# A change to a kernel

A Trainium2 kernel in raw Bass. Each change is traced through the code before it is run; then its result is given, and at the end why.

## The inputs

From the reference program:

~~~python
D_MODEL = 1024
BATCH = 1
SEQ = 512
DEPTH = 1
DEC_BATCH = 8
DEC_SEQ = 4
PAST_LEN = 2048
PAGE_SIZE = 128
ATT_HEADS = 8
ATT_KV_HEADS = 2
ATT_HEAD_DIM = 64
ATT_GROUP = ATT_HEADS // ATT_KV_HEADS
WINDOW = 128
ROPE_THETA = 10000.0
DN_HEADS = 4
DN_HEAD_DIM = 128
CONV_WIDTH = 4
DN_CHUNK = 64
MEM_LEN = 256
X_HEADS = 4
X_HEAD_DIM = D_MODEL // X_HEADS
N_KEYS = 128
N_EXPERTS = N_KEYS * N_KEYS
PEER_HEADS = 8
PEER_QDIM = 256
PEER_TOPK = 16
PEER_BLOCK = 128
LN_EPS = 1e-5
RMS_EPS = 1e-6
NEG_INF = -1e30
DEEPNORM_ALPHA = (2 * DEPTH) ** 0.25
DEEPNORM_BETA = (8 * DEPTH) ** -0.25
ATT_Q = ATT_HEADS * ATT_HEAD_DIM
ATT_KV = ATT_KV_HEADS * ATT_HEAD_DIM
DN_W = DN_HEADS * DN_HEAD_DIM
MIX_WIDTH = ATT_Q + DN_W
CONV_CH = 3 * DN_W
IN_SIZES = (ATT_Q, ATT_KV, ATT_KV, CONV_CH, DN_HEADS, DN_HEADS, DN_W)
IN_SPLITS = tuple(int(s) for s in np.cumsum(IN_SIZES)[:-1])
kernel_name = 'hymba_swa_gdn_peer_step'
~~~

The reference program's inputs, by name, type and shape:

~~~text
x_prompt: float32 [1, 512, 1024]
x_sample: float32 [8, 4, 1024]
cache_swa_k: float32 [1, 8, 128, 2, 64]
cache_swa_v: float32 [1, 8, 128, 2, 64]
state_dn: float32 [1, 8, 4, 128, 128]
state_dn_conv: float32 [1, 8, 3, 1536]
cache_mem_k: float32 [1, 8, 256, 4, 256]
cache_mem_v: float32 [1, 8, 256, 4, 256]
mem_prompt: float32 [1, 256, 1024]
w_in: float32 [1, 1024, 2824]
w_conv: float32 [1, 4, 1536]
dn_a_log: float32 [1, 4]
dn_dt_bias: float32 [1, 4]
dn_norm_g: float32 [1, 128]
attn_sinks: float32 [1, 8]
w_o: float32 [1, 1024, 1024]
ln1_g: float32 [1, 1024]
ln1_b: float32 [1, 1024]
w_cq: float32 [1, 1024, 1024]
w_ck: float32 [1, 1024, 1024]
w_cv: float32 [1, 1024, 1024]
w_co: float32 [1, 1024, 1024]
ln2_g: float32 [1, 1024]
ln2_b: float32 [1, 1024]
w_pq: float32 [1, 1024, 8, 256]
peer_keys1: float32 [1, 128, 128]
peer_keys2: float32 [1, 128, 128]
peer_u: float32 [1, 16384, 1024]
peer_v: float32 [1, 16384, 1024]
ln3_g: float32 [1, 1024]
ln3_b: float32 [1, 1024]
~~~

## The kernel

This version passes the check below. Parts that the changes do not touch are left out, as marked.

~~~python
from contextlib import ExitStack
import concourse.bass as bass
from concourse import mybir
F32 = mybir.dt.float32
F32R = mybir.dt.float32r
U32 = mybir.dt.uint32
ALU = mybir.AluOpType
ACT = mybir.ActivationFunctionType
AX = mybir.AxisListType.X
P = 128
D = 1024
KD = D // P
SEQ = 512
NB, NL = 8, 4
SAMP = NB * NL
TOK = SEQ + SAMP
# ... lines 17 to 24 left out
NK = 128
# ... lines 26 to 57 left out
A_XT = A_X + NT * D
A_FREE = A_XT + KD * TOK
# ... lines 60 to 104 left out
def words(c, at, *shape, rows=P):
    n = 1
    for s in shape:
        n *= s
    start = max(x for x in c.tensors if x <= at)
    v = c.tensors[start][0:rows, at - start:at - start + n]
    return shaped(v, *shape)
# ... lines 112 to 118 left out
def over(ap, axis, shape):
    return ap.unsqueeze(axis).broadcast_to(shape)
# ... lines 121 to 124 left out
HI, LO = 0, 1
QUADS = P // SAMP
def plain(ap):
    return ap.bitcast(F32)
def rounded(c, name, at, *shape):
    n = 1
    for s in shape:
        n *= s
    base = c.nc.lookup_mloc(c.tensors[0]).addr
    return shaped(c.nc.alloc_sbuf_tensor_at(name, [P, n], F32R, offset=base + 4 * at, align_bytes=16)[:, :], *shape)
def passes3(pe, out, weights, moving, start=True, stop=True):
    last = len(weights) - 1
    for k, (w, m) in enumerate(zip(weights, moving)):
        pe.matmul(out, w[HI], m[HI], start=start and k == 0, stop=False)
        pe.matmul(out, w[HI], m[LO], start=False, stop=False)
        ins = pe.matmul(out, w[LO], m[HI], start=False, stop=stop and k == last)
# ... lines 141 to 147 left out
A_HA = A_FREE
# ... lines 149 to 156 left out
A_RING = A_PXL + KD * TOK
W_RING = 3
PIECE = 2 * P
SLOT = KD * (PIECE + 8)
# ... lines 161 to 189 left out
def phase_project(c):
    nc, d = c.nc, c.dram
    xa = words(c, A_X, NT, D)
    xh, xl = rounded(c, "projected_x_high", A_XT, KD, TOK), rounded(c, "projected_x_low", A_PXL, KD, TOK)
# ... lines 194 to 199 left out
    raw = [words(c, A_RING + SLOT * i, SLOT) for i in range(W_RING)]
    low = [rounded(c, f"w_in_low{i}", A_RING + SLOT * i, SLOT) for i in range(W_RING)]
    high = [rounded(c, f"w_in_high{i}", A_RING + SLOT * (W_RING + i), SLOT) for i in range(W_RING)]
# ... lines 203 to 208 left out
    first = {item[1]: g for g, item in reversed(list(enumerate(plan)))}
    second = {p: next(g for g, item in enumerate(plan) if item[1] == p and g > first[p]) for p in range(len(PIECES))}
# ... lines 211 to 222 left out
    with nc.Block(no_gpsimd_drain=True) as block:
        @block.sync
        def _(sp):
# ... lines 226 to 228 left out
            def load_piece(p):
                c0, w = PIECES[p]
                sp.dma_start(piece(raw, p), d.w_in[0].rearrange("(k p) c -> p k c", p=P)[:, :, c0:c0 + w]).then_inc(piece_in[p % W_RING], 16)
# ... lines 232 to 254 left out
        def _(pe):
            pe.wait_ge(ident_in, 16)
            for g, item in enumerate(plan):
                if XG <= g - 8:
                    pe.wait_ge(evacuated, g - 7)
                elif g >= 8:
                    pe.wait_ge(x_lo, g - 7)
                kind, p = item[0], item[1]
                if p is not None and first[p] == g:
# ... lines 264 to 272 left out
                elif kind == "state":
# ... lines 274 to 276 left out
                elif kind == "conv":
# ... lines 278 to 281 left out
                elif kind == "turn":
# ... lines 283 to 286 left out
                elif kind == "new":
# ... lines 288 to 296 left out
        def _(act):
# ... lines 298 to 300 left out
            def split(p):
# ... lines 302 to 304 left out
                act.copy(piece(high, p), piece(raw, p)).then_inc(w_hi, 1)
            for g, item in enumerate(plan):
# ... lines 307 to 315 left out
                elif kind == "state":
                    act.copy(cw[:], src[:, 0:CCH * 28].rearrange("p (c j) -> p c j", j=28)).then_inc(evacuated, 1)
                    split(1)
                elif kind == "conv":
# ... lines 320 to 328 left out
                elif kind == "turn":
# ... lines 330 to 333 left out
                elif kind == "new":
                    q = item[2]
                    act.copy(nco[:, 512 * q:512 * q + 512], src[0:27]).then_inc(evacuated, 1)
                else:
# ... lines 338 to 344 left out
                    elif at > C_B:
# ... lines 346 to 354 left out
        def _(v):
            step = c.dve_step.on(v)
            def split(p):
                v.wait_ge(w_hi, p + 1)
                v.tensor_tensor(piece(low, p), piece(raw, p), plain(piece(high, p)), ALU.subtract).then_inc(w_lo, 1)
            v.memset(hc[:, :, 0:3], 0.0)
            v.memset(hd[:, 4, :], 0.0).then_inc(pads, 1)
            for g in range(XG):
# ... lines 363 to 365 left out
                v.tensor_tensor(xl[:, 4 * h:4 * h + 4, cols], bank(c, g % 8, 4 * r).rearrange("p (k t) -> p k t", k=4),
                                plain(xh[:, 4 * h:4 * h + 4, cols]), ALU.subtract).then_inc(x_lo, 1)
# ... lines 368 to 425 left out
assert W_SW1 + 224 <= A_NEWC and A_ROW + 108 <= A_FREE
# ... lines 427 to 430 left out
def phase_window(c):
# ... lines 432 to 449 left out
    memh, meml = rounded(c, "mem_high", A_MEMT, KD, MEM), rounded(c, "mem_low", A_XT, KD, MEM)
    w_mem = [words(c, a, KD, XD) for a in W_RAW]
    w_meml = [rounded(c, f"mem_weight_low{i}", a, KD, XD) for i, a in enumerate(W_RAW)]
    w_memh = [rounded(c, f"mem_weight_high{i}", a, KD, XD) for i, a in enumerate(W_HIGH)]
# ... lines 454 to 471 left out
    with nc.Block(no_gpsimd_drain=True) as block:
# ... lines 473 to 713 left out
        def _(v):
            step = c.dve_step.on(v)
            def keep_q(n, o, no):
                v.wait_ge(turned, no)
                v.tensor_copy(qt[:, 0:4, tile_cols(n)], bank(c, o).rearrange("p (j t) -> p j t", j=4)).then_inc(q_out, 1)
            def low_memory(i):
                v.wait_ge(mem_hi, i + 1)
                part = slice(4 * (i % 2), 4 * (i % 2) + 4), slice(P * (i // 2), P * (i // 2) + P)
                v.tensor_tensor(meml[:, *part], bank(c, 6 + i % 2).rearrange("p (k t) -> p k t", k=4), plain(memh[:, *part]), ALU.subtract).then_inc(mem_lo, 1)
            def split(i):
                v.wait_ge(w_hi, i + 1)
                v.tensor_tensor(w_meml[i % M_RING], w_mem[i % M_RING], plain(w_memh[i % 2]), ALU.subtract).then_inc(w_lo, 1)
# ... lines 726 to 835 left out
def phase_delta(c):
# ... lines 837 to 890 left out
    with nc.Block(no_gpsimd_drain=True) as block:
# ... lines 892 to 901 left out
        def _(pe):
# ... lines 903 to 945 left out
            def first(i):
# ... lines 947 to 972 left out
            for i in range(len(items) + 1):
                if i < len(items):
                    first(i)
# ... lines 976 to 1273 left out
M_G = A_FREE
# ... lines 1275 to 1303 left out
def phase_cross(c):
# ... lines 1305 to 1307 left out
    xh, xl = rounded(c, "x_high", A_XT, KD, TOK), rounded(c, "x_low", M_XL, KD, TOK)
    w_o = [words(c, M_WO + 2 * D * i, 2, D) for i in range(4)]
    w_oh, w_ol = ([rounded(c, f"w_o_{x}{i}", a + 2 * D * i, 2, D) for i in range(4)] for x, a in (("high", M_WOH), ("low", M_WO)))
    w_cq = [words(c, a, KD, 2 * P) for a in CQ_RAW]
    w_cql = [rounded(c, f"w_cq_low{i}", a, KD, 2 * P) for i, a in enumerate(CQ_RAW)]
    w_cqh = [rounded(c, f"w_cq_high{i}", a, KD, 2 * P) for i, a in enumerate(CQ_HIGH)]
    mkt, mv, mk = words(c, M_MKT, KD, MEM), words(c, M_MV, 2, D), words(c, M_CQ3, 2, D)
    w_co, w_coh, w_col = [None] * KD, [None] * KD, [None] * KD
    for k0, at, n in X_CO_LOW:
        raw, low = words(c, at, n, D), rounded(c, f"w_co_low{k0}", at, n, D)
        for k in range(n):
            w_co[k0 + k], w_col[k0 + k] = raw[:, k], low[:, k]
    for k0, at, n in X_CO_HIGH:
        high = rounded(c, f"w_co_high{k0}", at, n, D)
        for k in range(n):
            w_coh[k0 + k] = high[:, k]
    q, ol = words(c, X_Q, KD, TOK), rounded(c, "o_low", X_OL, KD, TOK)
# ... lines 1325 to 1347 left out
    k_in, v_in = [s(f"mem_k_in{i}") for i in range(2)], [s(f"mem_v_in{b}") for b in range(NB)]
# ... lines 1349 to 1363 left out
    with nc.Block(no_gpsimd_drain=True) as block:
        @block.sync
        def _(sp):
# ... lines 1367 to 1382 left out
            def load_values(b):
                sp.dma_start(vs[b % 6], d.cache_mem_v[0, b].rearrange("(m p) h c -> p m (h c)", p=P)).then_inc(v_in[b], 16)
# ... lines 1385 to 1410 left out
        def _(pe):
# ... lines 1412 to 1562 left out
            for b in range(NB):
                pe.wait_ge(v_in[b], 16)
# ... lines 1565 to 1584 left out
        def _(act):
            def keep_turned(sem, no, at, h, n, o):
                r = ROWS[n]
                act.wait_ge(sem, no + 1)
# ... lines 1589 to 1694 left out
        def _(v):
            step = c.dve_step.on(v)
            def low_turned(no, h, n, o):
                r = ROWS[n]
                v.wait_ge(x_hi, no + 1)
                cols = tile_cols(n)
                v.tensor_tensor(xl[:, 4 * h:4 * h + 4, cols], bank(c, o, 4 * r).rearrange("p (k t) -> p k t", k=4), plain(xh[:, 4 * h:4 * h + 4, cols]),
                                ALU.subtract).then_inc(x_lo, 1)
            v.wait_ge(x_hi, 1)
            v.tensor_tensor(xl[:, 0:4, SEQ:TOK], sample_mix, plain(xh[:, 0:4, SEQ:TOK]), ALU.subtract).then_inc(x_lo, 1)
            for j, (n, h) in enumerate(MIX_TURNS):
                low_turned(j + 1, h, n, j % 8)
            for p in range(4):
                v.wait_ge(wo_hi, p + 1)
                v.tensor_tensor(w_ol[p], w_o[p], plain(w_oh[p]), ALU.subtract).then_inc(wo_lo, 1)
# ... lines 1710 to 1717 left out
            def split_cq(p):
                v.wait_ge(cq_hi, p + 1)
                v.tensor_tensor(w_cql[p], w_cq[p], plain(w_cqh[p]), ALU.subtract).then_inc(cq_lo, 1)
# ... lines 1721 to 1761 left out
            def split_co(k):
                v.wait_ge(co_hi, k + 1)
                v.tensor_tensor(w_col[k], w_co[k], plain(w_coh[k]), ALU.subtract).then_inc(co_lo, 1)
# ... lines 1765 to 1783 left out
            for g in range(KD):
                v.wait_ge(o_hi, g + 1)
                v.tensor_tensor(ol[:, g, 0:SEQ], bank(c, g % 4), plain(xh[:, g, 0:SEQ]), ALU.subtract).then_inc(o_lo, 1)
# ... lines 1787 to 1802 left out
            v.tensor_tensor(ol[:, :, SEQ:TOK], bank(c, 4, KD * SAMP).rearrange("p (c t) -> p c t", c=KD), plain(xh[:, :, SEQ:TOK]),
# ... lines 1804 to 1810 left out
F_SC = A_FREE
# ... lines 1812 to 1818 left out
def phase_scores(c):
# ... lines 1820 to 1830 left out
    PAIRS = 3
    with nc.Block(no_gpsimd_drain=True) as block:
# ... lines 1833 to 1842 left out
        def _(pe):
# ... lines 1844 to 1848 left out
            def queries(h):
                pe.wait_ge(w_lo, h + 1)
                for i in range(4):
# ... lines 1852 to 1856 left out
                    ins = passes3(pe, bank(c, i, HALF), [[wr[:, h % 2, x, k, NK * ch:NK * ch + NK] for x in (HI, LO)] for k in range(KD)],
                                  [[xr[:, x, k, cols] for x in (HI, LO)] for k in range(KD)])
# ... lines 1859 to 1903 left out
        def _(v):
            for k in range(KD):
                v.wait_ge(x_hi, k + 1)
                v.tensor_tensor(xr[:, LO, k], xt[:, k], plain(xr[:, HI, k]), ALU.subtract).then_inc(x_lo, 1)
            def split(h):
                v.wait_ge(w_hi, h + 1)
                v.tensor_tensor(wr[:, h % 2, LO], w[:, h % 4], plain(wr[:, h % 2, HI]), ALU.subtract).then_inc(w_lo, 1)
# ... lines 1911 to 1922 left out
TG = 32
GT = 3
DN = SEQ - P
OCT = 8
BF16 = mybir.dt.bfloat16
DENSE = DN // P
NTG = DN // TG
# ... lines 1930 to 1933 left out
BEFORE = NQ - QT * NTG - 1
EACH = QG // (QT * UG)
PAIRS = PH * TOPK
PAIRS_EACH = PAIRS // QUADS
ROWSETS = PAIRS_EACH + PAIRS
# ... lines 1939 to 1944 left out
H_B = H_V + 3 * 256
H_K = H_B + 6 * 128
H_X = H_K + NT * 3 * 128
# ... lines 1948 to 1950 left out
H_C = H_G + 2 * UG * DN
H_RX = H_C + PH * WIDE
P_IDS = A_FREE - 2 * ROWSETS
P_HID = P_IDS + ROWSETS
assert H_RX + D <= P_IDS
F_GST = (F_SC, F_SC + NK * TG)
SEARCHED = A_FREE + 2 * KD * TOK + NT * 16 * NK + 4 * D + 6 * 4 * P + TOK
OUTPUTS = A_FREE + 4 * 4 * D + 4 * 4 * TOK
V_FIRST = A_FREE + 2 * KD * TOK
GATES_FIRST = SEARCHED + H_V - F_SC_END
F_LAST = F_SC + 4 * 16 * NK
assert 2 * NK * TG <= F_LAST - F_SC and 2 * DN <= H_K - H_V and 4 * DN <= PH * 256
SLOTS = (F_LAST, F_LAST + D, H_R, H_R + D, H_RX)
RING = len(SLOTS)
def after(eng, sem, n):
    if not isinstance(n, int) or n > 0:
        eng.wait_ge(sem, n)
UNROLL = 2
def span(eng, first, stop, body):
    assert (stop - first) % UNROLL == 0
    with eng.Fori(first, stop - UNROLL + 1, UNROLL) as i:
        body(i, first % 2)
        for more in range(1, UNROLL):
            body(i + more, (first + more) % 2)
def looped(eng, first, stop, last, body):
    for i in range(first):
        body(i, i % 2)
    span(eng, first, stop, body)
    for i in range(stop, last):
        body(i, i % 2)
def loads(i, slot):
    return 16 * (i // 2 + 1) if isinstance(i, int) else (i - slot) * 8 + 16
GATES_AT = 25
DOT_EVERY, LOW_EVERY = 2.2, 4.7
DOTS_BY = {4: 0, GT: 16, 0: 32, 1: 46, 2: 59}
def phase_hidden(c):
    nc, d = c.nc, c.dram
    xr = shaped(c.xr[:, :], 2, KD, TOK)
    xa, sc = words(c, A_X, NT, D), words(c, F_SC, NT, 16, NK)
    u, hid = words(c, H_U, 2, UG, D), words(c, H_G, 2, UG, DN)
    utr = shaped(c.utr[:, :], 2, 2, KD, P)
    best, where, keys16 = words(c, H_V, 16, 16), words(c, H_V + 256, 256).bitcast(U32), words(c, H_V + 512, 128).bitcast(BF16)
    where = where.rearrange("p (g k) -> p g k", g=16)
    cand, hot16 = words(c, H_C, PH, WIDE), words(c, H_E, 2 * D).bitcast(BF16)
    row = [words(c, H_B + 128 * i, 128) for i in range(6)]
    top, pair, hi, lo, hif, lof = row[0], row[1].bitcast(U32), row[2].bitcast(U32), row[3].bitcast(U32), row[4], row[5]
    tail, second = row[2], row[3]
    places = words(c, H_B + 512, 2, PAIRS)
    kept, kt = words(c, H_K, NT, 3, 128), words(c, H_T, 4, DN)
    gate, inv = words(c, H_V, DN), words(c, H_V + DN, DN)
    firm = plain(c.hot[:, :])
    hot2, gated = [firm[:, 0:OCT * P], firm[:, 2 * OCT * P:3 * OCT * P]], [firm[:, OCT * P:2 * OCT * P], words(c, H_HOT, OCT * P)]
    gst = [words(c, a, NK, TG) for a in F_GST]
    ident, iota, one_head = cst(c, K_ID, P), cst(c, K_IOTA, NK), cst(c, K_HEAD, P)
    xs, ring = words(c, H_X, D), [words(c, a, D) for a in SLOTS]
    small = plain(c.gate_hi[:, :])
    eid, head_sum, gates_of = small[:, 0:PAIRS], small[:, PAIRS:PAIRS + PH], {4: small[:, 256:384], GT: small[:, 384:512]}
    ids, hid_s = words(c, P_IDS, ROWSETS).bitcast(U32), words(c, P_HID, ROWSETS)
    s = c.sem
# ... lines 2010 to 2016 stand in the diff
        ("first_v", V_FIRST, (4, D)), ("first_gates", GATES_FIRST, (NTG, 4, TG)), ("first_hidden", GATES_FIRST + 4 * DN, (4, DN)))]
    turned, ut_kept, ut_low, hid_done, gelu_done = (s("expert_" + x) for x in ("u_turned", "u_kept", "u_low_set", "hidden_done", "gelu_done"))
    picked, pairs_turned, pairs_out, exps, sums, gates_set = (s("peer_" + x) for x in (
        "tile_picked", "pairs_turned", "pairs_turned_out", "gate_exps", "gate_sums", "gates_set"))
    hot_set, hot_first, made, gkept = s("gated_one_hots_set"), s("first_one_hots_set"), s("gates_made"), s("gates_kept")
    xs_in, ids_set, exp_s, gelu_s = s("sample_x_in"), s("expert_ids_set"), s("gathered_gate_exps"), s("gathered_gelu")
    row_in, row_used, gated_s = [s(f"expert_row_in{i}") for i in range(RING)], s("expert_row_used"), s("gathered_gates_set")
    u_rows = d.peer_u[0].rearrange("(b a) d -> a b d", a=P)
    def token_groups(eng, group, tokens):
        def body(tg, slot):
            for i in range(QT):
                for b in range(UG):
                    group(tg * QT + (BEFORE + i), (BEFORE + i) % 2, b)
                    tokens(tg, slot, i * UG + b)
        looped(eng, 2, NTG - 2, NTG, body)
    with nc.Block(no_gpsimd_drain=True) as block:
        @block.sync
        def _(sp):
            def load(q, slot):
                after(sp, turned, q * UG - UG)
                sp.dma_start(u[:, slot], u_rows[:, bass.ds(q * UG, UG)]).then_inc(u_in[slot], 16)
            def group(q, slot, b):
                if b == 0:
                    if not isinstance(q, int) or q + 1 < NQ:
                        load(q + 1, 1 - slot)
                else:
                    if not isinstance(q, int) or q > 0:
                        store(q - 1, 1 - slot)
            def store(q, slot):
                sp.wait_ge(gelu_done, q * UG + UG)
                sp.dma_start(c.hidden_dram[:, bass.ds(q * UG, UG), 0:DN], hid[:, slot]).then_inc(hid_stored[slot], 16)
            def store_gates(tg, slot):
                sp.wait_ge(gkept, tg * QG + QG)
                sp.dma_start(c.gates_dram[:, bass.ds(tg, 1)].rearrange("p g k t -> p (g k) t"), gst[slot]).then_inc(gates_stored[slot], 16)
# ... lines 2051 to 2056 stand in the diff
            looped(sp, 3, BEFORE, BEFORE, lambda q, slot: [group(q, slot, b) for b in range(UG)])
# ... lines 2058 to 2074 stand in the diff
        @block.tensor
        def _(pe):
            def turn(n, slot, b):
                after(pe, ut_low, n - 1)
                for k in range(KD):
                    ins = pe.transpose(bank(c, 4 * b, D)[:, P * k:P * k + P], u[:, slot, b, P * k:P * k + P], ident)
                ins.then_inc(turned, 1)
            def hidden(n, b, between, afterwards):
                pe.wait_ge(ut_kept, n + 1)
                after(pe, gelu_done, n - 1)
                o = bank(c, 2 + b, DN)
                for k in range(KD):
                    pe.matmul(o, utr[:, b, HI, k], xr[:, HI, k, 0:DN], start=(k == 0), stop=False)
                    pe.matmul(o, utr[:, b, HI, k], xr[:, LO, k, 0:DN], start=False, stop=False)
                between()
                pe.wait_ge(ut_low, n + 1)
                for k in range(KD):
                    ins = pe.matmul(o, utr[:, b, LO, k], xr[:, HI, k, 0:DN], start=False, stop=(k == KD - 1))
                ins.then_inc(hid_done, 1)
                afterwards()
            def nothing():
                pass
            def group(q, slot, b, between=nothing, afterwards=nothing):
                n = q * UG + b
                if b == 0:
                    turn(n + 1, slot, 1)
                elif not isinstance(q, int) or q + 1 < NQ:
                    pe.wait_ge(u_in[1 - slot], loads(q + 1, 1 - slot))
                    turn(n + 1, 1 - slot, 0)
                hidden(n, b, between, afterwards)
            def tokens(tg, i):
                g = tg * QG + i
                slot, first = i // 2 % 2, i % 2 * 4
                if first == 0:
                    pe.wait_ge(hot_set, tg * (QG // 2) + (i // 2 + 1))
                after(pe, gkept, g - 1)
                for t in range(4):
                    cols = slice(P * (first + t), P * (first + t) + P)
                    ins = pe.matmul(bank(c, 6 + i % 2)[:, P * t:P * t + P], hot2[slot][:, cols], gated[slot][:, cols], start=True, stop=True)
                ins.then_inc(made, 1)
            def sums_of_gates():
                pe.wait_ge(exps, 1)
                pe.matmul(bank(c, 6, DN), one_head, gate, start=True, stop=True).then_inc(sums, 1)
# ... lines 2118 to 2129 left out
            def body(tg, slot):
                for i in range(QT):
                    for b in range(UG):
                        at = (i * UG + b) * EACH
                        group(tg * QT + (BEFORE + i), (BEFORE + i) % 2, b, lambda: tokens(tg, at), lambda: tokens(tg, at + 1))
            looped(pe, 2, NTG - 2, NTG, body)
# ... lines 2136 to 2138 left out
        def _(act):
            def keep(n, b):
                after(act, hid_done, n - 1)
                act.wait_ge(turned, n + 1)
                act.copy(utr[:, b, HI], bank(c, 4 * b, D).rearrange("p (k a) -> p k a", k=KD)).then_inc(ut_kept, 1)
            def group(q, slot, b):
                n = q * UG + b
                if b == 0 or not isinstance(q, int) or q + 1 < NQ:
                    keep(n + 1, 1 - b)
                if b == 0:
                    after(act, hid_stored[slot], loads(q, slot) - 16)
                act.wait_ge(hid_done, n + 1)
                act.activation(hid[:, slot, b], bank(c, 2 + b, DN), ACT.Gelu_apprx_tanh).then_inc(gelu_done, 1)
# ... lines 2152 to 2154 left out
            def tokens(tg, slot, j):
                if j == 0:
                    after(act, gates_stored[slot], loads(tg, slot) - 16)
                for i in range(EACH * j, EACH * j + EACH):
                    act.wait_ge(made, tg * QG + (i + 1))
                    act.copy(gst[slot][:, :, 4 * i:4 * i + 4].rearrange("p k t -> p t k"), bank(c, 6 + i % 2).rearrange("p (t k) -> p t k", t=4)).then_inc(gkept, 1)
# ... lines 2161 to 2164 left out
            for i, n in enumerate((4, GT)):
# ... lines 2166 to 2177 left out
            act.wait_ge(row_used, ROWSETS)
            act.activation(hid_s, hid_s, ACT.Gelu_apprx_tanh).then_inc(gelu_s, 1)
        @block.gpsimd
        def _(pool):
            pool.wait_ge(ids_set, 1)
            for no in range(ROWSETS):
                i = no % RING
                if no == PAIRS_EACH:
                    pool.wait_ge(ids_set, 2)
                after(pool, row_used, no - RING + 1)
                pool.indirect_dma_start(out=ring[i], out_offset=None, in_=d.peer_u[0],
                                        in_offset=bass.IndirectOffsetOnAxis(ap=ids[:, no:no + 1], axis=0)).then_inc(row_in[i], 16)
        @block.vector
        def _(v):
            step = c.dve_step.on(v)
            lows, dots, spent = [0], [0], [0.0, 0.0]
            def low():
                n = lows[0]
                v.wait_ge(ut_kept, n + 1)
                v.tensor_tensor(utr[:, n % 2, LO], bank(c, 4 * (n % 2), D).rearrange("p (k a) -> p k a", k=KD), plain(utr[:, n % 2, HI]),
                                ALU.subtract).then_inc(ut_low, 1)
                lows[0] += 1
            def dot():
                no = dots[0]
                v.wait_ge(row_in[no % RING], 16 * (no // RING + 1))
                v.scalar_tensor_tensor(ring[no % RING], ring[no % RING], 1.0, xs if no < PAIRS_EACH else xa[:, GT], ALU.mult, ALU.mult,
                                       accum_out=hid_s[:, no:no + 1]).then_inc(row_used, 1)
# ... lines 2205 to 2288 left out
            for i in range(QUADS):
                r = slice(SAMP * i, SAMP * i + SAMP)
                ins = v.tensor_copy(ids[r, 0:PAIRS_EACH], eid[r, PAIRS_EACH * i:PAIRS_EACH * i + PAIRS_EACH])
            ins.then_inc(ids_set, 1)
            v.wait_ge(xs_in, 16 * QUADS)
            pick(GT, DOTS_BY[GT]).then_inc(picked, 1)
            v.wait_ge(picked, 2)
            step(v.scalar_tensor_tensor(tail, kept[:, GT, 0], float(NK), kept[:, GT, 1], ALU.mult, ALU.add))
            v.tensor_copy(ids[:, PAIRS_EACH:], tail).then_inc(ids_set, 1)
            for n in range(3):
                pick(n, DOTS_BY[n]).then_inc(picked, 1)
                v.wait_ge(picked, n + 3)
                if n == 1:
# ... lines 2302 to 2304 left out
                    step(divided(GT, 1))
            while lows[0] < UG * BEFORE:
                low()
            v.wait_ge(sums, 1)
            step(v.reciprocal(inv, bank(c, 6, DN)))
            v.tensor_tensor(kt[:, 3], gate, inv, ALU.mult).then_inc(gates_set, 1)
            v.wait_ge(gates_set, 1)
            low()
            before, octets = dots[0], NTG * QG // 2 + 3
            for o in range(NTG * QG // 2):
                t0, slot = OCT * o, o % 2
                after(v, made, 2 * (o - 1))
                keys, k2 = over(iota, 1, [P, OCT, NK]), hot2[slot].rearrange("p (t k) -> p t k", t=OCT)
                k1 = gated[slot].rearrange("p (t k) -> p t k", t=OCT)
                v.tensor_tensor(k1, keys, over(kt[:, 0, t0:t0 + OCT], 2, [P, OCT, NK]), ALU.is_equal).then_inc(hot_first, 1)
                v.tensor_tensor(k2, keys, over(kt[:, 1, t0:t0 + OCT], 2, [P, OCT, NK]), ALU.is_equal)
                v.wait_ge(hot_first, o + 1)
                v.tensor_tensor(k1, k1, over(kt[:, 3, t0:t0 + OCT], 2, [P, OCT, NK]), ALU.mult).then_inc(hot_set, 1)
                if lows[0] < NK:
                    low()
                while dots[0] < min(ROWSETS, before - (before - ROWSETS) * (o + 1) // octets):
                    dot()
            while lows[0] < NK:
                low()
            while dots[0] < ROWSETS:
                dot()
            v.wait_ge(gelu_s, 1)
            v.tensor_tensor(hid_s[:, PAIRS_EACH:], hid_s[:, PAIRS_EACH:], gates_of[GT], ALU.mult).then_inc(gated_s, 1)
            for i in range(QUADS):
                r = slice(SAMP * i, SAMP * i + SAMP)
                v.tensor_tensor(hid_s[r, 0:PAIRS_EACH], hid_s[r, 0:PAIRS_EACH], gates_of[4][r, PAIRS_EACH * i:PAIRS_EACH * i + PAIRS_EACH], ALU.mult).then_inc(gated_s, 1)
# ... lines 2336 to 2342 stand in the diff
O_GH = O_H1 + GB * DN
# ... lines 2344 to 2357 stand in the diff
    xa = words(c, A_X, NT, D)
    vv, gated = words(c, O_V, 2, 2, D), words(c, O_GH, 2, DN)
    assert nc.lookup_mloc(c.tensors[A_FREE]).addr - nc.lookup_mloc(c.tensors[0]).addr == 4 * OUTPUTS
    first, *handed = c.handed
# ... lines 2362 to 2368 stand in the diff
    stats, mean, root, eps = words(c, O_ST, NT, 12), words(c, O_ST + NT * 12, NT, 2), words(c, O_ST + NT * 14, NT), words(c, O_ST + NT * 15, 1)
    ident = cst(c, K_ID, P)
    s = c.sem
    v_in, g_in, h_in = ([s(f"{x}_in{i}") for i in range(2)] for x in ("expert_v", "gates", "hidden"))
    v_hi, v_lo, gated_set, g_hi, g_lo, out_done, tile_out = (s("expert_" + x) for x in (
        "v_high_set", "v_low_set", "gated", "gated_high_set", "gated_low_set", "out_done", "tile_out"))
    x_hi, x_lo, x_added, one_set, eps_set = (s(x) for x in ("x3_high_set", "x3_low_set", "x3_added", "identity_rounded", "eps_set"))
    row_in, row_used = [s(f"value_row_in{i}") for i in range(V_RING)], s("value_row_used")
    norm_in, quads_added = s("last_gain_and_bias_in"), s("sample_quads_added")
    var_set, std_set, y_set, stored = (s("last_" + x) for x in ("variance_set", "deviation_set", "half_tile_set", "y_stored"))
    v_rows = d.peer_v[0].rearrange("(b a) d -> a b d", a=P)
    STATIC, TAIL = 4, 4
    ORDER = [GT, 4, 0, 1, 2]
    place = {n: i for i, n in enumerate(ORDER)}
# ... lines 2383 to 2388 stand in the diff
            def body(g, slot):
                if isinstance(g, int) and g == 0:
                    return
                if isinstance(g, int) and g == 1:
                    for e in range(2):
                        sp.dma_start(vv[:, e], v_rows[:, GB + 2 * e:GB + 2 * e + 2]).then_inc(v_in[e], 16)
                    for i in range(2):
                        sp.wait_ge(c.hid_stored[i], 16 * (NQ // 2))
                after(sp, gated_set, (g - 1) * GB)
                sp.dma_start(gt[slot].rearrange("p g b t -> p g (b t)"),
                             c.gates_dram[:, :, bass.ds(g * GB, GB)].rearrange("p g b t -> p g (b t)")).then_inc(g_in[slot], 16)
                sp.dma_start(ht[slot], c.hidden_dram[:, bass.ds(g * GB, GB), 0:DN]).then_inc(h_in[slot], 16)
# ... lines 2401 to 2408 stand in the diff
            looped(sp, STATIC, NG - TAIL, NG, body)
            for i, n in enumerate(ORDER):
                dst = d.y_prompt[0, P * n:P * n + P] if n < 4 else d.y_sample.rearrange("b l d -> (b l) d")
                for h in range(2):
                    cols = slice(512 * h, 512 * h + 512)
                    sp.wait_ge(y_set, 2 * i + h + 1)
                    sp.dma_start(dst[:, cols], xa[0:ROWS[n], n, cols]).then_inc(stored, 16)
            sp.wait_ge(stored, 16 * 2 * NT)
        @block.tensor
        def _(pe):
            def product(slot, b, x, y, t, start=False, stop=False):
                for h in range(2):
                    ins = pe.matmul(bank(c, 2 * t + h), gr[:, slot, x, DN * b + P * t:DN * b + P * t + P], vr[:, slot, y, D * b + 512 * h:D * b + 512 * h + 512],
                                    start=start, stop=stop)
                return ins
            def body(g, slot):
                if isinstance(g, int) and g == NG - 1:
                    return
                for b in range(GB):
                    n = g * GB + b
                    pe.wait_ge(v_hi, n + 1)
                    pe.wait_ge(g_hi, n + 1)
                    for t in range(DENSE):
                        product(slot, b, HI, HI, t, start=isinstance(n, int) and n == 0)
                    pe.wait_ge(v_lo, n + 1)
                    for t in range(DENSE):
                        product(slot, b, HI, LO, t)
                    pe.wait_ge(g_lo, n + 1)
                    for t in range(DENSE):
                        ins = product(slot, b, LO, HI, t)
                    ins.then_inc(out_done, 1)
                    if isinstance(n, int) and n in X_AT:
# ... lines 2441 to 2445 left out
                                ins = pe.matmul(bank(c, 2 * t + h), one, x[:, 512 * h:512 * h + 512], start=False, stop=False)
                        ins.then_inc(x_added, 1)
                    if isinstance(n, int) and n == SUM_AT:
                        pe.wait_ge(row_used, ROWSETS)
                        for h in range(2):
                            ins = pe.matmul(bank(c, 6 + h, rows=SAMP), cst(c, K_SEL, SAMP), acc[:, 512 * h:512 * h + 512], start=True, stop=True)
                        ins.then_inc(quads_added, 1)
            looped(pe, STATIC, NG - TAIL, NG, body)
            for t in range(DENSE):
                for b in range(GB):
                    n, slot = (NG - 1) * GB + b, (NG - 1) % 2
                    if t == 0:
                        pe.wait_ge(v_lo, n + 1)
                        pe.wait_ge(g_lo, n + 1)
                    product(slot, b, HI, HI, t)
                    product(slot, b, HI, LO, t)
                    ins = product(slot, b, LO, HI, t, stop=b == GB - 1)
                ins.then_inc(tile_out, 1)
            pe.wait_ge(tile_out, DENSE)
        @block.scalar
        def _(act):
            def deviation(n):
                r = ROWS[n]
                act.wait_ge(var_set, place[n] + 1)
                act.activation(root[0:r, n:n + 1], mean[0:r, n, 1:2], ACT.Sqrt, bias=eps[0:r]).then_inc(std_set, 1)
            jobs = {ROWS_BY + 2: lambda: deviation(GT), ROWS_BY + 5: lambda: deviation(4)}
            def body(g, slot):
                for b in range(GB):
                    n = g * GB + b
                    after(act, out_done, n - 7)
                    if isinstance(g, int) and g == 0:
                        act.wait_ge(c.first_v, 32)
                    elif b % 2 == 0:
# ... lines 2479 to 2485 stand in the diff
                    if isinstance(n, int) and n in X_AT:
                        t = X_AT[n]
                        if t == 0:
                            act.copy(one, ident).then_inc(one_set, 1)
                        else:
                            act.wait_ge(x_added, t)
                        act.activation(xh, xa[:, t], ACT.Identity, scale=ALPHA).then_inc(x_hi, 1)
                    if isinstance(n, int) and n in jobs:
                        jobs[n]()
            act.wait_ge(eps_set, 1)
            looped(act, STATIC, NG - TAIL, NG, body)
            for t in range(DENSE):
                deviation(t)
        @block.gpsimd
        def _(pool):
# ... lines 2501 to 2506 stand in the diff
        def _(v):
            step = c.dve_step.on(v)
            added = [0]
            def values(upto):
                for no in range(added[0], min(upto, ROWSETS)):
                    row, into, g = ring[no % V_RING], acc if no < PAIRS_EACH else acc_g, gate_q[:, no:no + 1]
                    v.wait_ge(row_in[no % V_RING], 16 * (no // V_RING + 1))
                    after(v, row_used, no)
                    if no in (0, PAIRS_EACH):
                        ins = v.tensor_scalar(into, row, g, None, ALU.mult)
                    else:
                        ins = v.scalar_tensor_tensor(into, row, g, into, ALU.mult, ALU.add)
                    ins.then_inc(row_used, 1)
                added[0] = max(added[0], min(upto, ROWSETS))
            def statistics(n, halves):
                r = ROWS[n]
                for h in range(2):
                    ins = v.bn_stats(stats[0:r, n].rearrange("p (h s) -> p h s", h=2)[:, h], halves[h])
                step(ins)
                v.bn_aggr(mean[0:r, n], stats[0:r, n]).then_inc(var_set, 1)
            def centred(n, x):
                r = ROWS[n]
                v.wait_ge(norm_in, 32)
                v.wait_ge(var_set, place[n] + 1)
                step(v.scalar_tensor_tensor(xa[0:r, n], x, mean[0:r, n, 0:1], gain[0:r], ALU.subtract, ALU.mult))
            def finished(n):
                r = ROWS[n]
                v.wait_ge(std_set, place[n] + 1)
                step(v.reciprocal(root[0:r, n:n + 1], root[0:r, n:n + 1]))
                for h in range(2):
                    x = xa[0:r, n, 512 * h:512 * h + 512]
                    v.scalar_tensor_tensor(x, x, root[0:r, n:n + 1], bias[0:r, 512 * h:512 * h + 512], ALU.mult, ALU.add).then_inc(y_set, 1)
            def halves_of(x):
                return [x[:, 512 * h:512 * h + 512] for h in range(2)]
            def tile3():
                v.wait_ge(row_used, ROWSETS)
                step(v.scalar_tensor_tensor(xa[:, GT], xa[:, GT], ALPHA, acc_g, ALU.mult, ALU.add))
                statistics(GT, halves_of(xa[:, GT]))
            def samples():
                x = xa[0:SAMP, 4]
                v.wait_ge(quads_added, 1)
                for h, part in enumerate(halves_of(x)):
                    ins = v.scalar_tensor_tensor(part, part, ALPHA, bank(c, 6 + h, rows=SAMP), ALU.mult, ALU.add)
                step(ins)
                statistics(4, halves_of(x))
# ... lines 2552 to 2558 stand in the diff
                slot = g % 2
                if g == 0:
                    v.wait_ge(c.first_gated, 48)
                elif b == 0:
                    v.wait_ge(g_in[slot], 16 * (g // 2 + slot))
                    v.wait_ge(h_in[slot], 16 * (g // 2 + slot))
                after(v, g_lo, n - 1)
                v.tensor_tensor(gated[:, b % 2].rearrange("p (g t) -> p g t", t=TG), ht[slot][:, b].rearrange("p (g t) -> p g t", t=TG),
                                gt[slot][:, :, b], ALU.mult).then_inc(gated_set, 1)
# ... lines 2568 to 2574 stand in the diff
                values(-(-(n - 1) * ROWSETS // (ROWS_BY - 1)))
                v.wait_ge(g_hi, n + 1)
                v.tensor_tensor(gr[:, slot, LO, DN * b:DN * b + DN], gated[:, b % 2], plain(gr[:, slot, HI, DN * b:DN * b + DN]),
                                ALU.subtract).then_inc(g_lo, 1)
                if n in X_AT:
                    t = X_AT[n]
                    v.wait_ge(x_hi, t + 1)
# ... lines 2582 to 2587 stand in the diff
                centred(t, c.ps[:, 1024 * t:1024 * t + 1024])
                finished(t)
            v.wait_ge(y_set, 2 * NT)
def phase_finish(c):
    pass
_INS = ["x_prompt", "x_sample", "cache_swa_k", "cache_swa_v", "state_dn", "state_dn_conv", "cache_mem_k", "cache_mem_v",
        "mem_prompt", "w_in", "w_conv", "dn_a_log", "dn_dt_bias", "dn_norm_g", "attn_sinks", "w_o", "ln1_g", "ln1_b",
        "w_cq", "w_ck", "w_cv", "w_co", "ln2_g", "ln2_b", "w_pq", "peer_keys1", "peer_keys2", "peer_u", "peer_v",
        "ln3_g", "ln3_b"]
_OUTS = [("y_prompt", (1, SEQ, D)), ("y_sample", (NB, NL, D)), ("swa_k_prompt", (1, 1, P, 2, HD)),
         ("swa_v_prompt", (1, 1, P, 2, HD)), ("dn_state_prompt", (1, 1, DNH, DK, DK)), ("dn_conv_prompt", (1, 1, 3, CONV)),
         ("mem_k_prompt", (1, 1, MEM, XH, D // XH)), ("mem_v_prompt", (1, 1, MEM, XH, D // XH)),
         ("swa_k_sample", (1, NB, P, 2, HD)), ("swa_v_sample", (1, NB, P, 2, HD)),
         ("dn_state_sample", (1, NB, DNH, DK, DK)), ("dn_conv_sample", (1, NB, 3, CONV))]
def run_phases(c, phases):
    nc = c.nc
    for phase in phases:
        own = []
        c.sem = lambda name: own.append(nc.alloc_semaphore(name)) or own[-1]
        phase(c)
        nc.clear_and_free_semaphores(own)
        nc.all_engine_barrier()
def hymba_step(nc, dram):
    with ExitStack() as ctx:
        c = Program(nc, dram)
        c.shared_sem = lambda name: ctx.enter_context(nc.semaphore(name))
        c.ps = ctx.enter_context(nc.psum_tensor("ps", [P, 8 * 512], F32))
        c.dve_step = Steps(c.shared_sem("dve_step"))
        c.act_step = Steps(c.shared_sem("act_step"))
        c.gates_dram = nc.dram_tensor("gates", (P, NTG, NK, TG), F32)[:, :, :, :]
        c.hidden_dram = nc.dram_tensor("hidden", (P, NK, TOK), F32)[:, :, :]
        c.tensors = {0: ctx.enter_context(nc.sbuf_tensor("kept", [P, A_FREE], F32))}
# ... lines 2620 to 2624 left out
        with ExitStack() as layer:
            memory(layer, "layer", A_FREE, ARENA)
# ... lines 2627 to 2640 left out
        with ExitStack() as outputs:
            c.vr = high_low(outputs, "v_high_low", 4 * GB * D)
            c.gr = high_low(outputs, "gated_high_low", 4 * GB * TOK)
            memory(outputs, "outputs", A_FREE, O_END)
            run_phases(c, (phase_combine,))
        with ExitStack() as finish:
            memory(finish, "last_norm", A_FREE, A_FREE + 3 * D)
# ... lines 2648 to 2665 left out
~~~

## The check

Each version is built for the chip and then run in the instruction-level simulator with its race detector on. The run must end, and the outputs must be finite and agree with the reference within bounds. A version can fail by a data race, a semaphore race, a deadlock, NaN or inf, wrong values, a read of memory that it has not written, or a refusal by the build. The simulator fills memory that was never written with NaN and refuses most reads of bytes that still belong to an earlier tile.

## Change 1, to the kernel above

~~~diff
--- before.py
+++ after.py
@@ -2010,7 +2010,7 @@
     u_in, gates_stored = ([s(f"{x}{i}") for i in range(2)] for x in ("expert_u_in", "gates_stored"))
     hid_stored = c.hid_stored = [c.shared_sem(f"hidden_stored{i}") for i in range(2)]
     c.first_v, c.first_gated = c.shared_sem("first_expert_v_in"), c.shared_sem("first_gates_in")
-    v_rows = d.peer_v[0].rearrange("(b a) d -> a b d", a=P)
+    v_rows, gates_moved = d.peer_v[0].rearrange("(b a) d -> a b d", a=P), s("first_gates_moved")
     where_is = lambda x: (nc.lookup_mloc(c.tensors[x]).addr - nc.lookup_mloc(c.tensors[0]).addr) // 4
     assert where_is(F_SC) == V_FIRST + F_SC - F_GST[0] and where_is(F_SC_END) == SEARCHED
     v_first, gates_first, hid_first = c.handed = [plain(rounded(c, name, at, *shape)) for name, at, shape in (
@@ -2051,6 +2051,24 @@
             def tokens(tg, slot, j):
                 if j == 1 and (not isinstance(tg, int) or tg > 0):
                     store_gates(tg - 1, 1 - slot)
+                if isinstance(tg, int) and tg == NTG - 1:
+                    first_values(j)
+            def first_values(j):
+                if j == 1:
+                    sp.wait_ge(gates_set, 1)
+                    sp.dma_start(gates_first[:, NTG - 2], gst[0][:, 0:4]).then_inc(gates_moved, 16)
+                if j == 2:
+                    for i in range(2):
+                        sp.wait_ge(hid_stored[i], 16)
+                        sp.wait_ge(gates_stored[i], 16 * (NTG // 2 - 1))
+                    sp.dma_start(hid_first, c.hidden_dram[:, 0:4, 0:DN]).then_inc(c.first_gated, 16)
+                    sp.dma_start(gates_first[:, 0:NTG - 2].rearrange("p g b t -> p g (b t)"),
+                                 c.gates_dram[:, 0:NTG - 2, 0:4].rearrange("p g b t -> p g (b t)")).then_inc(c.first_gated, 16)
+                if j == 3:
+                    sp.wait_ge(gates_moved, 16)
+                    sp.wait_ge(gates_stored[0], 16 * (NTG // 2))
+                    for e in range(2):
+                        sp.dma_start(v_first[:, 2 * e:2 * e + 2], v_rows[:, 2 * e:2 * e + 2]).then_inc(c.first_v, 16)
             load(0, 0)
             for i in range(QUADS):
                 sp.dma_start(xs[SAMP * i:SAMP * i + SAMP], xa[0:SAMP, 4]).then_inc(xs_in, 16)
@@ -2058,17 +2076,7 @@
             token_groups(sp, group, tokens)
             group(NQ - 1, 1, 0)
             group(NQ - 1, 1, 1)
-            sp.wait_ge(gates_stored[0], 16 * (NTG // 2))
-            for e in range(2):
-                sp.dma_start(v_first[:, 2 * e:2 * e + 2], v_rows[:, 2 * e:2 * e + 2]).then_inc(c.first_v, 16)
             store_gates(NTG - 1, (NTG - 1) % 2)
-            for i in range(2):
-                sp.wait_ge(hid_stored[i], 16)
-            sp.wait_ge(gates_set, 1)
-            sp.dma_start(hid_first, c.hidden_dram[:, 0:4, 0:DN]).then_inc(c.first_gated, 16)
-            sp.wait_ge(gates_stored[1], 16 * (NTG // 2 - 1))
-            sp.dma_start(gates_first[:, 0:NTG - 1].rearrange("p g b t -> p g (b t)"),
-                         c.gates_dram[:, 0:NTG - 1, 0:4].rearrange("p g b t -> p g (b t)")).then_inc(c.first_gated, 16)
             sp.dma_start(gates_first[:, NTG - 1], gst[1][:, 0:4]).then_inc(c.first_gated, 16)
             store(NQ - 1, 1)
             sp.wait_ge(gates_stored[1], 16 * (NTG // 2))
@@ -2336,7 +2344,7 @@
             v.wait_ge(gated_s, 1 + QUADS)
 GB = 4
 NG = NK // GB
-V_RING = 4
+V_RING = 8
 O_V = A_FREE
 O_G1 = O_V + 2 * 2 * D
 O_H1 = O_G1 + GB * DN
@@ -2344,14 +2352,14 @@
 O_BIAS = O_GH + 2 * DN
 O_G0 = A_FREE + GATES_FIRST - OUTPUTS
 O_R = O_G0 + 2 * GB * DN
-O_END = O_R + (V_RING - 1) * D
+O_END = O_R + 3 * D
 assert O_BIAS + D <= O_G0
 O_A = A_XT
 O_AG = O_A + D
 O_RX = O_AG + D
 O_ST = O_RX + D
 assert O_ST + NT * 16 + 1 <= P_IDS and K_SWA + D <= K_IOTA
-ROWS_BY = 116
+ROWS_BY = 118
 X_LOW = 4 * GB * DN
 def phase_combine(c):
     nc, d = c.nc, c.dram
@@ -2362,7 +2370,7 @@
     gt, ht = [handed[0], words(c, O_G1, NTG, GB, TG)], [handed[1], words(c, O_H1, GB, DN)]
     vr, gr = shaped(c.vr[:, :], 2, 2, GB * D), shaped(c.gr[:, 0:X_LOW], 2, 2, GB * DN)
     xh, xl, one = (c.gr[:, a:a + n] for a, n in ((X_LOW, D), (X_LOW + D, D), (X_LOW + 2 * D, P)))
-    ring = [words(c, a, D) for a in (O_R, O_R + D, O_R + 2 * D, O_RX)]
+    ring = [words(c, a, D) for a in (O_R, O_R + D, O_R + 2 * D, O_RX, *(O_V + D * i for i in range(2 * 2)))]
     acc, acc_g = words(c, O_A, D), words(c, O_AG, D)
     ids, gate_q = words(c, P_IDS, ROWSETS).bitcast(U32), words(c, P_HID, ROWSETS)
     gain, bias = cst(c, K_SWA, D), words(c, O_BIAS, D)
@@ -2383,6 +2391,11 @@
     X_AT = {2: 0, 5: 1, 8: 2}
     SUM_AT = ROWS_BY + 1
     assert GB * (NG - TAIL) <= ROWS_BY and X_LOW + 2 * D + P <= 4 * GB * TOK
+    raw_at = [plain(rounded(c, f"raw_v{i}", A_FREE + GB * D * (2 * i + LO), GB, D)) for i in range(2)]
+    def raw_v(g, slot, b):
+        if isinstance(g, int) and g < 2:
+            return first[:, b] if g == 0 else vv[:, b // 2, b % 2]
+        return raw_at[slot][:, b]
     with nc.Block(no_gpsimd_drain=True) as block:
         @block.sync
         def _(sp):
@@ -2401,8 +2414,8 @@
                 if isinstance(g, int) and g == 1:
                     return
                 for e in range(2):
-                    sp.wait_ge(v_lo, (g - 1) * GB + (2 * e + 2))
-                    sp.dma_start(vv[:, e], v_rows[:, bass.ds(g * GB + 2 * e, 2)]).then_inc(v_in[e], 16)
+                    sp.wait_ge(out_done, (g - 2) * GB + (2 * e + 2))
+                    sp.dma_start(raw_at[slot][:, 2 * e:2 * e + 2], v_rows[:, bass.ds(g * GB + 2 * e, 2)]).then_inc(v_in[e], 16)
                 if isinstance(g, int) and g == 2:
                     sp.dma_start(gain, d.ln3_g[0].partition_broadcast(P)).then_inc(norm_in, 16)
                     sp.dma_start(bias, d.ln3_b[0].partition_broadcast(P)).then_inc(norm_in, 16)
@@ -2479,7 +2492,7 @@
                         act.wait_ge(v_in[b // 2], g * 16)
                     if isinstance(n, int) and n == GB:
                         act.wait_ge(v_lo, GB)
-                    raw = first[:, b] if isinstance(g, int) and g == 0 else vv[:, b // 2, b % 2]
+                    raw = raw_v(g, slot, b)
                     act.copy(vr[:, slot, HI, D * b:D * b + D], raw).then_inc(v_hi, 1)
                     act.wait_ge(gated_set, n + 1)
                     act.copy(gr[:, slot, HI, DN * b:DN * b + DN], gated[:, b % 2]).then_inc(g_hi, 1)
@@ -2501,6 +2514,8 @@
             pool.wait_ge(c.hid_stored[1], 16 * (NQ // 2))
             for no in range(ROWSETS):
                 after(pool, row_used, no - V_RING + 1)
+                if no == 4:
+                    pool.wait_ge(v_lo, 2 * GB)
                 pool.indirect_dma_start(out=ring[no % V_RING], out_offset=None, in_=d.peer_v[0],
                                         in_offset=bass.IndirectOffsetOnAxis(ap=ids[:, no:no + 1], axis=0)).then_inc(row_in[no % V_RING], 16)
         @block.vector
@@ -2552,7 +2567,7 @@
             def rest(n):
                 centred(n, xa[0:ROWS[n], n])
                 finished(n)
-            jobs = {ROWS_BY + 1: tile3, ROWS_BY + 3: lambda: rest(GT), ROWS_BY + 4: samples, ROWS_BY + 6: lambda: rest(4)}
+            jobs = {ROWS_BY + 1: tile3, ROWS_BY + 3: lambda: rest(GT), ROWS_BY + 4: samples}
             v.memset(eps, LN_EPS).then_inc(eps_set, 1)
             for n in range(NK):
                 g, b = n // GB, n % GB
@@ -2568,7 +2583,7 @@
                 v.wait_ge(v_hi, n + 1)
                 if n == GB:
                     v.wait_ge(v_lo, GB)
-                raw = first[:, b] if g == 0 else vv[:, b // 2, b % 2]
+                raw = raw_v(g, slot, b)
                 v.tensor_tensor(vr[:, slot, LO, D * b:D * b + D], raw, plain(vr[:, slot, HI, D * b:D * b + D]), ALU.subtract).then_inc(v_lo, 1)
                 if n == 2:
                     v.wait_ge(c.hid_stored[1], 16 * (NQ // 2))
@@ -2582,6 +2597,7 @@
                     v.scalar_tensor_tensor(xl, xa[:, t], ALPHA, plain(xh), ALU.mult, ALU.subtract).then_inc(x_lo, 1)
                 if n in jobs:
                     jobs[n]()
+            rest(4)
             for t in range(DENSE):
                 v.wait_ge(tile_out, t + 1)
                 statistics(t, [bank(c, 2 * t + h) for h in range(2)])
~~~

### Trace

1. The hunks, in order.
 - Semaphore `gates_moved` is added in `phase_hidden`.
 - `first_values(j)` is added at tg = 11. It moves `gst[0]`, `hidden_dram`, `gates_dram` and `v_rows` into `gates_first`, `hid_first` and `v_first`.
 - The matching tail copies and their waits are removed.
 - `V_RING` goes from 4 to 8. `O_END` keeps the same value, and `ROWS_BY` goes from 116 to 118.
 - `ring` gains four slots at `O_V + D * i`, which are the bytes of `vv`.
 - `raw_at` and `raw_v` are added, aliases of the LO halves of `c.vr`.
 - SP's V loads for g >= 2 go to `raw_at[slot]` and wait on `out_done`.
 - ScalarE and VectorE take their raw operand from `raw_v`.
 - Pool waits for `v_lo` >= 8 before row 4.
 - `rest(4)` moves out of `jobs` to after the loop.

2. Constants. DN = 384 and TG = 32 give NTG = 12. QUADS = 128/32 = 4, PAIRS = 8*16 = 128 (PEER_HEADS by PEER_TOPK), PAIRS_EACH = 32, ROWSETS = 160. GB = 4 and NG = 32. The definitions of QT, UG and QG are left out. `tokens(tg, at)` with `at + 1` implies EACH = 2, so j runs over 0..3 if UG = 2 and QT = 2.

3. `first_values(1)` at tg = 11. Is `gst[0]` complete when it is copied? `store_gates(10, 0)` comes just before it on SP and waits for `gkept` >= 10*QG + QG, so every ScalarE copy of tg 10 is done. tg 11 uses `gst[1]`. Both readers of `gst[0]` only read. Closed.

4. Are the bytes under `gates_first` free? GATES_FIRST maps to H_V and spans 1536 words, up to H_K; `hid_first` covers the next 1536. These hold `gate`, `inv`, the `row` buffers and `kept`. `sp.wait_ge(gates_set, 1)` follows the last printed read of `gate` and `inv`, and `gkept` for tg 10 implies that the one-hots of tg 10 were built from `kt`. Some readers of `kept` are left out. On the printed lines `divided(GT, 1)` comes before `gates_set` in VectorE's order.

5. `first_values(2)`. Can `wait_ge(gates_stored[0], 80)` be met by a mixture with the store of tg 10? Before writing tg 10, ScalarE waits for `loads(10, 0) - 16` = 80, and the tg 10 store waits on those copies. The value was therefore 80 before the sixth store was issued. For slot 1, tgs 1, 3, 5, 7 and 9 give 80, and tg 11 is not yet stored. The read takes tgs 0..9; tg 10 comes from `gst[0]` and tg 11 from `gst[1]`, so all twelve are covered. `first_gated` receives 16+16+16 = 48, which is what VectorE waits for.

6. `first_values(3)`. `v_first` covers exactly `gst[0]` (4*D = 4096 = NK*TG words). SP waits for `gates_moved` at 16 and `gates_stored[0]` at 96, which is six full stores, so both readers of `gst[0]` have finished. The wait also finishes the `gates_moved` copy before the phase clears its semaphores. Closed.

7. `raw_at`. `c.vr` is shaped (slot, HI/LO, GB*D), so LO of slot 0 is at word 4096 and LO of slot 1 at 12288 from A_FREE. The OUTPUTS arithmetic, 4*4*D + 4*4*TOK, agrees with `c.vr` standing first. The load for g, e waits for `out_done` >= (g-2)*4 + 2e + 2. At g = 2, e = 0 that is 2: PE has finished b = 0 and 1 of group 0 in slot 0. At g = 3, e = 1 it is 8: all of group 1. At g = 31, e = 1 it is 120, the end of group 29. PE's products of those b read `vr[..., LO, ...]` before incrementing, and they waited on `v_hi` and `v_lo`, so earlier reads of the raw bytes are over too.

8. Does the subtraction in place lose data? VectorE waits for `v_hi` >= n+1, so ScalarE has already read raw. Output and first input are the same addresses element by element. The Trainium skill's page on VectorE gives `tensor_tensor` no 2x_2P mode, so the split-half hazard does not arise. Does `v_first`, words 8704..12800, collide with slot 1? The first slot 1 writes, at n = 4, wait for `v_lo` >= GB, so group 0's reads are over. Closed.

9. New ring slots 4..7 lie on `vv`, which holds group 1's raw values. `if no == 4: pool.wait_ge(v_lo, 2 * GB)` protects them. `v_lo` reaches 8 only after VectorE has subtracted for n = 7, and ScalarE's copies precede that through `v_hi`. The overwrite is safe. The question left is whether anything needed to reach 8 depends on row 4.

10. VectorE's loop by hand. After the `v_lo` subtraction of n, and after the `if n == 2` wait, comes the unconditional `values(-(-(n - 1) * ROWSETS // (ROWS_BY - 1)))`, the ceiling of (n-1)*160/117.
 - n = 0: -1, nothing.
 - n = 1: 0, nothing.
 - n = 2: 2, rows 0 and 1.
 - n = 3: ceil(2.74) = 3, row 2.
 - n = 4: ceil(4.10) = 5, rows 3 and 4.
 At n = 4 the call executes `v.wait_ge(row_in[4], 16)` for no = 4. By then `v_lo` has been incremented for n = 0..4, so it is 5.

11. Pool's side. Rows 0..3 are issued. For no = 4, `after(pool, row_used, -3)` is no wait, and then comes `pool.wait_ge(v_lo, 8)`. The gather that increments `row_in[4]` stands behind this wait. Does anything else raise `row_in[4]` or `v_lo`? In the printed code the gather is the only incrementer of `row_in[no % V_RING]`, and VectorE's `tensor_tensor` the only one of `v_lo`. VectorE can produce increments 6, 7 and 8 only at n = 5, 6 and 7, after the blocked wait in its own stream. Pool waits on VectorE, and VectorE on Pool.

12. Does this hang on rounding? The margin at n = 4 is small (480/117 = 4.10), but n = 5 asks for ceil(5.47) = 6 rows and n = 6 for ceil(6.84) = 7, both before `v_lo` can be 8. The cycle closes at any of these. The deeper ring does not help, because row 4 itself is held back.

13. Remaining places. `rest(4)` after the loop needs `std_set` >= 2. ScalarE's `deviation(4)` at n = 123 waits for `var_set` >= 2, which `samples` at n = 122 supplies, so this order would hold. `O_R + 3 * D` equals the former `(4 - 1) * D`, and the four added row semaphores are few. No illegal operand appears: the raw loads target SBUF through plain views.

14. Weighing. Handing over the first group early and putting raw V in the LO halves are both ordered on the printed lines. The Pool/VectorE cycle is met in the combine phase at n = 4 on every schedule, and no race found comes before it. The forecast is a hang: VectorE at `row_in[4]`, Pool at `v_lo` >= 8, and the other engines stalled behind them.

Verdict before the run: it deadlocks (chance of passing: 3 in 100).

### Result

The version failed with a semaphore race.

~~~text
SemaphoreRace: SP (I-13289) increments semaphore 102:expert_v_in0 from 16 to 32 and is not ordered after Activation (I-14376)'s wait for it >= 16, which can be met by SP (I-13279) (incremented it to 16) and also by this update: on hardware the wait may pass after either.
~~~

## Trying a fix

SP I-13279 is group 1's load into `vv`, raising expert_v_in0 to 16; I-13289 is group 2's, raising it to 32. Activation's wait, I-14376, is group 1's. Before the change group 2 waited for `v_lo` >= 6, beyond that wait. The changed line waits for `out_done` >= 2, group 0 only, so both loads share one count in flight; later groups and `v_in[1]` repeat this. One semaphore per slot and half keeps the early load: `out_done` then covers ScalarE's wait two groups back. Waiting on `v_hi` would delay loads. Counts become `(g + slot) * 8`. Behind it stands the deadlock of steps 10 to 12: VectorE wants row 4 at n = 4, Pool holds it until `v_lo` reaches 8. VectorE must ask for only four rows until n = 8.

~~~diff
--- before.py
+++ after.py
@@ -2379,4 +2379,5 @@
     s = c.sem
     v_in, g_in, h_in = ([s(f"{x}_in{i}") for i in range(2)] for x in ("expert_v", "gates", "hidden"))
+    v_in += [s(f"expert_v_in{i}") for i in (2, 3)]
     v_hi, v_lo, gated_set, g_hi, g_lo, out_done, tile_out = (s("expert_" + x) for x in (
         "v_high_set", "v_low_set", "gated", "gated_high_set", "gated_low_set", "out_done", "tile_out"))
@@ -2405,5 +2406,5 @@
                 if isinstance(g, int) and g == 1:
                     for e in range(2):
-                        sp.dma_start(vv[:, e], v_rows[:, GB + 2 * e:GB + 2 * e + 2]).then_inc(v_in[e], 16)
+                        sp.dma_start(vv[:, e], v_rows[:, GB + 2 * e:GB + 2 * e + 2]).then_inc(v_in[2 + e], 16)
                     for i in range(2):
                         sp.wait_ge(c.hid_stored[i], 16 * (NQ // 2))
@@ -2416,5 +2417,5 @@
                 for e in range(2):
                     sp.wait_ge(out_done, (g - 2) * GB + (2 * e + 2))
-                    sp.dma_start(raw_at[slot][:, 2 * e:2 * e + 2], v_rows[:, bass.ds(g * GB + 2 * e, 2)]).then_inc(v_in[e], 16)
+                    sp.dma_start(raw_at[slot][:, 2 * e:2 * e + 2], v_rows[:, bass.ds(g * GB + 2 * e, 2)]).then_inc(v_in[2 * slot + e], 16)
                 if isinstance(g, int) and g == 2:
                     sp.dma_start(gain, d.ln3_g[0].partition_broadcast(P)).then_inc(norm_in, 16)
@@ -2490,5 +2491,5 @@
                         act.wait_ge(c.first_v, 32)
                     elif b % 2 == 0:
-                        act.wait_ge(v_in[b // 2], g * 16)
+                        act.wait_ge(v_in[2 * slot + b // 2], (g + slot) * 8)
                     if isinstance(n, int) and n == GB:
                         act.wait_ge(v_lo, GB)
@@ -2588,5 +2589,5 @@
                 if n == 2:
                     v.wait_ge(c.hid_stored[1], 16 * (NQ // 2))
-                values(-(-(n - 1) * ROWSETS // (ROWS_BY - 1)))
+                values(4 if GB <= n < 2 * GB else -(-(n - 1) * ROWSETS // (ROWS_BY - 1)))
                 v.wait_ge(g_hi, n + 1)
                 v.tensor_tensor(gr[:, slot, LO, DN * b:DN * b + DN], gated[:, b % 2], plain(gr[:, slot, HI, DN * b:DN * b + DN]),
~~~

Each V semaphore now has one load in flight, and its next increment follows ScalarE's earlier wait through `v_hi` and `out_done`. Groups 1, 2, 3 and 4 count 16, 16, 32 and 32. VectorE reaches `v_lo` = 8 without row 4, then asks for ten rows at n = 8; at n = 118 it still has all 160. Two more semaphores are needed. Left-out lines in the hidden phase, and addresses reused by its early copies, remain the main risk. Chance of passing: 83 in 100.

The patched version passed the check.

The race detector reported no race in the patched version, which was not run on a chip. The patch cures the semaphore race and keeps the early loads. The `values(4 if GB <= n < 2 * GB ...` line breaks the trace's cycle by the code, but no run tested it alone. It adds row 3 at n = 4, no row at n = 5 to 7, and leaves row 4 and the rows after it until n = 8. "VectorE must ask for only four rows until n = 8" is too strong: Pool waiting for `v_lo` >= `no + 1` on rows 4 to 7 would also do.

## Why change 1 failed

An increment that a wait does not count is safe when ordered after the wait, or after the increments that the wait counted; the dropped `v_lo` wait gave the first order, through `v_hi`. The Trainium skill's page on DMA adds that with two DMAs in flight on one semaphore, the later one's engine completions can fill the count, so each in-flight slot needs its own. A chip could read stale `vv`; not run.

The trace in hindsight. Step 7 went wrong. It quoted the new `out_done` wait and tested only whether the bytes of `raw_at` were free. It never asked what the dropped `v_lo` wait had done for `v_in[e]`. Listing the `v_in[e]` increments of g = 1 and g = 2 beside `act.wait_ge(v_in[b // 2], g * 16)` would have shown it.

Step 14's "no race found comes before it" rested on that gap, and so did its claim that putting raw V in the LO halves is ordered on the printed lines: the bytes are ordered, the semaphore is not. The racing load needs `out_done` 2 and `gated_set` 4, both of which can be reached from group 0 alone, before VectorE blocks at n = 4.

The cycle of steps 10 to 12 holds by the code. The failing run was stopped by the race and reported no deadlock, and the patched version changed both places at once, so no run showed the cycle by itself.

To carry over. When the wait before a load is dropped or made earlier, check the DMA's completion semaphore as well as the bytes: if the consumer's wait for the previous load on that semaphore does not count the new load, the new load must still be ordered after that wait, or after the previous load's completion. A semaphore per slot keeps this rule, but makes the previous load on it an older one.
